# A change to a kernel

A Trainium2 kernel in raw Bass. Each change is traced through the code before it is run; then its result is given, and at the end why.

## The inputs

From the reference program:

~~~python
D_MODEL = 2048
BATCH = 1
SEQ = 256
DEPTH = 1
CTX_LEN = 256
GRID_W = 64
ATTN_HEADS = 8
ATTN_HEAD_DIM = 64
ATTN_VALUE_DIM = 2 * ATTN_HEAD_DIM
ATTN_WIDTH = ATTN_HEADS * ATTN_VALUE_DIM
QK_WIDTH = 2 * ATTN_HEADS * ATTN_HEAD_DIM
ROPE_THETA = 10000.0
Q_BLOCK = 128
POOL_WINDOWS = (2, 4, 8, 16)
POOL_GROUPS = len(POOL_WINDOWS)
POOL_WIDTH = D_MODEL // 2
POOL_GROUP_DIM = POOL_WIDTH // POOL_GROUPS
N_BRANCHES = 2
D_FF = 4 * D_MODEL
EPS = 1e-6
Q_OFF = 0
K_OFF = Q_OFF + QK_WIDTH
V_OFF = K_OFF + QK_WIDTH
P_OFF = V_OFF + ATTN_WIDTH
G_OFF = P_OFF + POOL_WIDTH
IN_WIDTH = G_OFF + N_BRANCHES * D_MODEL
DEPTH_2 = 2
N_MIXERS = 3
HEAD_DIM = 64
ROPE_DIM = HEAD_DIM // 4
ROPE_THETA_2 = 500000.0
NORM_EPS = 1e-5
A_HEADS = D_MODEL // HEAD_DIM
A_KV_HEADS = A_HEADS // 8
A_GROUP = A_HEADS // A_KV_HEADS
A_WIDTH = A_HEADS * HEAD_DIM
A_KV_WIDTH = A_KV_HEADS * HEAD_DIM
A_IN = 2 * A_WIDTH + 2 * A_KV_WIDTH
A_WINDOW = 128
A_QBLOCK = 128
B_HEADS = D_MODEL // HEAD_DIM
def setup_inputs(seed=0):
    out = dict(first_inputs(seed))
    for name, value in second_inputs(seed + 1).items():
        if name != "x":
            out[name + "_2"] = value
    return out
def setup_inputs(seed=0):
    import zlib
    import numpy as np
    out = dict(_drawn_inputs(seed))
    spreads = {}
    factors = {'q_norm_w': 4.414,
     'k_norm_w': 3.638,
     'lambda_q1': 8.0,
     'lambda_q2': 3.935,
     'norm_w_2': 8.0,
     'final_norm_w_2': 2.784,
     'a_sinks_2': 8.0,
     'b_cmp_k_pos_2': 8.0,
     'b_cmp_k_w1_2': 3.632,
     'b_cmp_k_w2_2': 3.637,
     'b_cmp_v_pos_2': 6.603}
    for name, (base, spread) in spreads.items():
        noise = np.random.default_rng([zlib.crc32(name.encode()), seed]).standard_normal(out[name].shape)
        drawn = base * np.exp(spread * noise) if base else spread * noise
        out[name] = __import__('jax').numpy.asarray(drawn.astype(out[name].dtype))
    for name, factor in factors.items():
        out[name] = (out[name] * factor).astype(out[name].dtype)
    return out
~~~

## The kernel

This version passes the check below. Parts that the changes do not touch are left out, as marked.

~~~python
from contextlib import ExitStack
import concourse.bass as bass
import concourse.mybir as mybir
import numpy as np
F32, F32R, I32 = mybir.dt.float32, mybir.dt.float32r, mybir.dt.int32
ACT = mybir.ActivationFunctionType
ALU = mybir.AluOpType
AX = mybir.AxisListType
P = 128
D = 2048
KT = D // P
NW = 512
UK = 4
L = 256
# ... lines 15 to 19 left out
HD = 64
# ... lines 21 to 26 left out
PHASES = [("front", 32, 48), ("att", 32, 8), ("up", 16, 8), ("wo", 16, 4),
          ("mlp", 128, 48), ("a_in", 20, 5), ("a_z", 16, 4), ("a_out", 16, 4), ("b_att", 29, 8), ("b_z", 16, 4),
          ("b_out", 16, 4)]
UNIT, GROUP = {}, {}
UNITS = _g = 0
for _name, _nu, _ng in PHASES:
    UNIT[_name], GROUP[_name] = UNITS, _g
    UNITS, _g = UNITS + _nu, _g + _ng
FRONT = [("u", 0), ("u", 1), ("k", 0), ("k", 1), ("q", 0), ("q", 1), ("v", 0), ("v", 1)]
FRONT_COLS = {"q": 0, "k": W1, "v": 2 * W1, "u": 3 * W1}
# ... lines 37 to 47 stand in the diff
for _u in range(UNITS):
    LOADS += ["plain"] + CONDITIONS_LOADED.get(_u, 0) * ["mod"]
LOAD_OF_UNIT = [n for n, kind in enumerate(LOADS) if kind == "plain"]
LOAD_OF_COND = [n for n, kind in enumerate(LOADS) if kind == "mod"]
BUILDS = [("front", 16), ("mix", 8), ("mlp", 8), ("hidden", 32),
          ("a", 8), ("b", 8)]
BUILD = {}
_b = 0
for _name, _nb in BUILDS:
    BUILD[_name] = _b
    _b += _nb
RMS = {"rows": 0, "att1": 1, "mlp": 25, "a": 26, "b": 27, "final": 28}
# ... lines 60 to 72 left out
def plus(base, step, i):
    return base if i is None else base + step * i
def dit_kernel(nc, a, out):
    ctx = ExitStack()
    sb = lambda n, s, d=F32: ctx.enter_context(nc.sbuf_tensor(n, s, d))
    sem = lambda n: ctx.enter_context(nc.semaphore(n))
    v3 = lambda ap, n: ap.rearrange("p (t n) -> p t n", n=n)
    raw = sb("raw", [P, 4, UK, NW])
    whi = sb("whi", [P, 2, UK, NW], F32R)
    wlo = sb("wlo", [P, 2, UK, NW], F32R)
# ... lines 83 to 86 left out
    qkv = sb("qkv", [P, 10240])
    with nc.sbuf_tensor("front", [P, 8192], F32), nc.sbuf_tensor("ghi", [P, KT, L], F32R) as ghi, \
# ... lines 89 to 101 left out
    sel = sb("sel", [P, P + 2])
# ... lines 103 to 121 left out
    qk6 = v3(qkv[:, 0:6144], W1)
    v1 = v3(qkv[:, 6144:10240], W1)
# ... lines 124 to 128 left out
    cflat = sb("cflat", [P, 2 * KT + 30])
    cvec = cflat[:, 0:2 * KT].rearrange("p (k c) -> p k c", c=2)
# ... lines 131 to 138 left out
    slabT = rows[:, 2304:3072]
    orow, osq = v3(rows[:, 3840:4096], VD), rows[:, 3200:3328]
    modrow2 = rows[:, 3328:3840]
    upa, upb = v3(res[:, 0:1024], NW), v3(res[:, 1024:2048], NW)
    yacc = v3(big[:, 0:4096], D)
    gated_out = v3(qkv[:, 0:1024], NW)
# ... lines 145 to 151 stand in the diff
    causal, windowed = tab[:, 0:384], tab[:, 384:640]
    cmp_mask, cmp_any = tab[:, 640:670], tab[:, 670:672]
    norm, norm_q, norm_half = (silu_c[:, 0, 8 + T * n:8 + T * n + T] for n in range(3))
    sq_part = silu_c[:, 1, 8:16].rearrange("p (t n) -> p t n", t=T)
    mean_o, rstd_o = silu_c[:, 0, 14:15], silu_c[:, 0, 15:16]
    rope_t = [qkv[:, 9472 + 128 * n:9472 + 128 * (n + 1)] for n in range(4)]
    kv_a = v3(qkv[:, 0:1024], NW)
    items = lambda x, n: x.rearrange("p (c u n) -> p c u n", c=2, u=2)[:, :, :, 0:n]
    queries_of = lambda x: x.rearrange("p (g t j n) -> p g t j n", g=KVG, t=T, j=4)
    kT_a, qT_a = qkv[:, 1024:2048], qkv[:, 2048:6144]
    kv6 = v3(qkv[:, 0:3072], 1536)
    qT_b, kTs, kTw = qkv[:, 3072:7168], qkv[:, 7168:8192], qkv[:, 8192:9216]
# ... lines 164 to 168 left out
    ATTN["a"].update(
        qT=queries_of(qT_a), kT=(kT_a, kT_a), gate=qkv[:, 6144:7168], half=4 * [qkv[:, 7168:8192]], norm=qkv[:, 9216:9472],
        norm_w=qkv[:, 7168:7424].rearrange("p (t n) -> p t n", t=T),
        prob=[rows[:, 1040 * n:1040 * (n + 1)] for n in range(2)], probT=(rows[:, 2080:3104], qkv[:, 8192:9216]),
# ... lines 173 to 175 left out
    ATTN["b"].update(
        qT=queries_of(qT_b), kT=(kTs, kTw), gate=qkv[:, 9216:10240], half=half_b, norm=tab[:, 384:640],
# ... lines 178 to 185 left out
    w2c = qkv[:, 9216:9472].rearrange("p (w k n) -> p w k n", w=2, k=2)
    hx, hy, hz = (z2[0:60, 0, 256 * n:256 * (n + 1)] for n in range(3))
    hT, hT_wide = v3(z2[:, 0, 768:888], 60), v3(z2[:, 1, 0:960], 480)
    gT = qkv[:, 9984:10240]
# ... lines 190 to 192 left out
    fin_w, fin_junk = qkv[:, 3072:5120], v3(qkv[:, 5120:9216], D)
    acc = ctx.enter_context(nc.psum_tensor("acc", [P, 4, NW], F32))
    turn = ctx.enter_context(nc.psum_tensor("turn", [P, 2, NW], F32))
    aux = ctx.enter_context(nc.psum_tensor("aux", [P, 2, NW], F32))
    aux_flat = aux[:, :, :].rearrange("p b n -> p (b n)")
    turn_flat = turn[:, :, :].rearrange("p b n -> p (b n)")
    raw_in = [sem(f"raw_in{i}") for i in range(4)]
    hi_ready, lo_ready = sem("hi_ready"), sem("lo_ready")
    units_used, cond_used, shared_done = sem("units_used"), sem("cond_used"), sem("shared_done")
# ... lines 202 to 209 left out
    modcol_ready, modcol_taken = sem("modcol_ready"), sem("modcol_taken")
    modrow_ready, bias_in, c_in, rows_in = sem("modrow_ready"), sem("bias_in"), sem("c_in"), sem("rows_in")
# ... lines 212 to 218 left out
    cond_summed, ones_set = sem("cond_summed"), sem("ones_set")
# ... lines 220 to 242 left out
    def front_done(eng, p):
        (quarter, n) = divmod(p, 12)
        b, rows = FRONT_PRODUCTS[n]
        if FRONT[b][0] in "kv" and rows == 0:
            before = [c for c, r in FRONT_PRODUCTS[:n] if r == 0 and FRONT[c][0] in "kv"]
            eng.wait_ge(shared_done, 4 * quarter + len(before) + 1)
        else:
            eng.wait_ge(units_used, 2 * (8 * quarter + b) + 2)
    def chained(eng, signal):
        count = [0, 0]
        def link(ins, i=None):
            count[0] += 1
            ins.then_inc(signal, 1)
            eng.wait_ge(signal, plus(count[0], count[1], i))
        def looped(per, turns):
            count[1] = per
            start = count[0]
            def end():
                assert count[0] - start == per, (count[0] - start, per)
                count[0], count[1] = start + per * turns, 0
            return end
        return link, looped
    block = ctx.enter_context(nc.Block())
    @block.sync
    def _(sp):
        count = {"load": 0, "plain": 0, "mod": 0}
        def load(kind, src, narrow=False):
            n = count["load"]
            assert LOADS[n] == kind
            count["load"], count[kind] = n + 1, count[kind] + 1
            if n >= 4:
# ... lines 274 to 283 stand in the diff
            c = count["mod"]
# ... lines 285 to 291 stand in the diff
            load("mod", a["w_mod"][k * 512:(k + 1) * 512, c0:c0 + NW])
        def load_unit(src, narrow=False):
            u = count["plain"]
            load("plain", src, narrow)
            for _ in range(CONDITIONS_LOADED.get(u, 0)):
# ... lines 297 to 304 left out
        for _ in range(CONDITIONS_FIRST):
# ... lines 306 to 313 left out
        for j in range(4):
            for k in range(4):
                up = (a["w_b_up"], a["w_a_up"])[k // 2]
                load_unit(up[(k % 2) * 512:(k % 2 + 1) * 512, j * NW:(j + 1) * NW])
# ... lines 318 to 337 left out
        for half in range(2):
            for t, through in enumerate((final_act, final_dve)):
                cols = slice(half * W1, (half + 1) * W1)
                sp.wait_ge(through, half + 1)
                sp.dma_start(out[t * P:(t + 1) * P, cols], rows3[:, t, cols]).then_inc(out_sent, 16)
        sp.wait_ge(out_sent, 64)
    @block.gpsimd
    def _(pool):
# ... lines 346 to 385 left out
        pool.wait_ge(modcol_taken, 1 + CONDITIONS1 + 8)
        pool.memset(ones, 1.0).then_inc(ones_set, 1)
# ... lines 388 to 390 left out
        pool.wait_ge(acc_freed, GROUP["wo"])
# ... lines 392 to 423 left out
    def _(act):
        for signal in (head_sq, exp1):
            act.sem_inc(signal, 1)
        link, looped = chained(act, act_chain)
        def split_halves(first, n, i=None, per=0, loads=0):
            loads = loads or per
            for k, half in ((h // 2, h % 2) for h in range(first, first + n)):
                if k < UNITS:
                    n = LOAD_OF_UNIT[k]
                    if half == 0:
                        act.wait_ge(raw_in[n % 4], plus(16 * (n // 4 + 1), 4 * loads, i))
                    if k >= 2:
                        act.wait_ge(units_used, plus(2 * k - 3 + half, 2 * per, i))
                    on = slice(half * UK // 2, (half + 1) * UK // 2)
                    act.activation(whi[:, k % 2, on], raw[:, n % 4, on], ACT.Copy).then_inc(hi_ready, 1)
        def split(u, n, i=None, per=0, loads=0):
            split_halves(2 * u, 2 * n, i, per, loads)
# ... lines 441 to 444 left out
        def build(g, k, dst, scale=None, shift=None, i=None, per=0):
            bank = turn[:, g % 2, :]
            act.wait_ge(turned, plus(g + 1, per, i))
            out2 = dst[:, k:k + 2, :].rearrange("p k n -> p (k n)")
            if scale is None:
                act.activation(out2, bank, ACT.Copy).then_inc(hi_rounded, 1)
# ... lines 451 to 454 left out
            else:
# ... lines 456 to 461 left out
                act.activation(out2, mtmp[:, g % 2, :], ACT.Copy).then_inc(hi_rounded, 1)
# ... lines 463 to 467 left out
        act.activation(cols1[:, :], aux[:, 0, 0:P], ACT.Copy).then_inc(cols_ready, 1)
# ... lines 469 to 475 left out
        def copy_front_condition(m):
            act.wait_ge(cond_used, 4 * m + 4)
            act.wait_ge(modcol_ready, 1 + m)
            act.activation(modrow1, aux[:, 0, :], ACT.Copy).then_inc(modrow_ready, 1)
        def front_build(n):
# ... lines 481 to 489 left out
            for c in range(2):
                kt = 4 * quarter + 2 * pair + c
# ... lines 492 to 494 left out
            act.activation(dst.rearrange("p k n -> p (k n)"), mtmp[:, n % 2, :], ACT.Copy).then_inc(hi_rounded, 1)
        def take_product(p):
            front_done(act, p)
            act.activation(front_destination(p), banks(p), ACT.Copy).then_inc(acc_freed, 1)
        copy_front_condition(0)
        act.wait_ge(setup_turned, 2)
        act.activation(cols2[:, :], turn[:, 0, 0:V_END], ACT.Copy).then_inc(cols_ready, 1)
# ... lines 502 to 534 left out
        u0, g0 = UNIT["att"], GROUP["att"]
# ... lines 536 to 541 left out
        def copy_head(h):
            act.wait_ge(head_turned, h + 1)
            act.activation(heads[:, h, :], aux[:, 1, 256:512], ACT.Copy, scale=cols2[:, V_SUBLN:V_SUBLN + 1]).then_inc(headT_ready, 1)
        def round_up(g):
            src = dT[:, 2 * g:2 * g + 2, :] if g < 4 else heads[:, 2 * g - 8:2 * g - 6, :]
            act.wait_ge(units_used, 2 * (UNIT["up"] - 4 + 2 * (g // 4) + 1) + 2)
# ... lines 548 to 551 left out
            act.activation(xhi[:, 2 * g:2 * g + 2, :], src, ACT.Copy).then_inc(up_hi, 1)
        for h in range(HEADS1):
            act.wait_ge(slab_turned, 1 + (h + 1))
            act.activation(slabT, aux_flat[:, 0:768], ACT.Copy).then_inc(slabT_ready, 1)
# ... lines 556 to 561 left out
            def copy_probs(t):
                act.wait_ge(attn_turned, plus(t + 1, T, h))
                act.activation(probT, aux[:, 0, :], ACT.Copy).then_inc(attnT_ready, 1)
            def copy_output(t):
                act.wait_ge(head_out, plus(t + 1, T, h))
                act.activation(orow[:, t, :], aux[:, 1, 0:VD], ACT.Copy).then_inc(head_sq, 1)
# ... lines 568 to 584 left out
            act.wait_ge(modcol_ready, 1 + plus(CONDITIONS1, 1, h))
            act.wait_ge(cond_used, plus(COND["att"] + 4, 4, h))
            act.activation(modrow2, acc[:, 2, :], ACT.Copy).then_inc(modrow_ready, 1)
            copy_output(1)
            split(u0 + 5, 1, h, 4, 8)
        for g in range(4, 7):
# ... lines 591 to 600 stand in the diff
        u0 = UNIT["up"]
        for i in range(4):
# ... lines 603 to 611 stand in the diff
            for t in range(T):
                act.activation(junk[:, t, cols], res3[:, t, cols], ACT.Square, accum_out=sq_part[:, t, n:n + 1])\
                   .then_inc(sumsq_ready, 1)
        for n in range(4):
            split(UNIT["wo"] + 4 * n + 2, 1)
            if n == 0:
                build_mix(3)
            split(UNIT["wo"] + 4 * n + 3, 3)
            squares(n, GROUP["wo"] + n, rows3)
        act.wait_ge(rstd_ready, RMS["mlp"] + 1)
        for n in range(4):
            cols = slice(n * NW, (n + 1) * NW)
            act.activation(rows3[:, 0, cols], res3[:, 0, cols], ACT.Copy, scale=rstd[:, 0:1]).then_inc(normed_act, 1)
        for g in range(8):
            build(BUILD["mlp"] + g, 2 * g, xhi, lambda k: scale_x[:, k:k + 1], lambda k: shift_x[:, k:k + 1])
        def quarter(e, u0, b0, loads=16):
# ... lines 628 to 662 left out
        def copy_turned(name):
            act.wait_ge(flat_turned, FLAT[name] + 1)
            act.activation(FLAT_TO[name], turn_flat, ACT.Copy).then_inc(flat_copied, 1)
        def copy_norm(n, at):
            act.wait_ge(norm_turned, n + 1)
            act.activation(at["norm"], aux[:, 1, 0:L], ACT.Copy).then_inc(norm_copied, 1)
        u0 = UNIT["a_in"]
        for g in range(5):
# ... lines 671 to 683 left out
            if g == 0:
                act.wait_ge(norm_ready, 1)
                scaled(kv_a, banks(0), ACT.Copy, norm).then_inc(acc_freed, 1)
            else:
                scaled(q2[:, :, (g - 1) * NW:g * NW], banks(g), ACT.Copy, norm_q).then_inc(acc_freed, 1)
        def attention(name):
# ... lines 690 to 707 left out
            def copy_probs(q):
# ... lines 709 to 712 left out
                act.activation(at["probT"][q % 2][:, 0:2 * keys], turn[:, 0, 0:2 * keys], ACT.Copy).then_inc(probsT_ready[0], 1)
            def gate_tanhs(g):
                act.wait_ge(acc_freed, GROUP[at["z"]] + g + 1)
                act.wait_ge(taken, r0 + 2 * g)
                act.activation(at["gate"], at["half"][g], ACT.Tanh).then_inc(gate_tanh, 1)
            def outputs(n):
                g, t = divmod(n, T)
                act.wait_ge(taken, r0 + n + 1)
                act.activation(ghi[:, 4 * g:4 * g + 4, t * P:(t + 1) * P], v3(at["o"][n], P), ACT.Copy).then_inc(o_hi, 1)
# ... lines 722 to 747 left out
        u0, g0 = UNIT["b_att"], GROUP["b_att"]
        for n in range(4):
# ... lines 750 to 760 left out
            if n < 3:
                scaled(kv6[:, :, n * NW:(n + 1) * NW], banks(g0 + n), ACT.Copy, norm).then_inc(acc_freed, 1)
            else:
                act.activation(gT, banks(g0 + 3)[:, 0, 0:L], ACT.Copy).then_inc(gT_ready, 1)
        def step(kind, n):
# ... lines 766 to 769 left out
            elif kind == "hidden":
                act.wait_ge(hid_ready, n + 1)
                act.activation(hx, aux[0:60, 0, 0:256], ACT.Copy).then_inc(gelu_x, 1)
                act.wait_ge(gelu_arg, n + 1)
                act.activation(hy, hy, ACT.Tanh, scale=0.7978845608028654).then_inc(gelu_tanh, 1)
            elif kind == "turn_hidden":
                act.wait_ge(hT_turned, n + 1)
                if n == 0:
                    act.activation(hT, v3(aux[:, 1, 0:120], 60), ACT.Copy).then_inc(hT_ready, 1)
# ... lines 779 to 784 left out
            elif kind == "out":
# ... lines 786 to 791 left out
                else:
                    act.activation(v_all, aux[0:HG * NC, 0, 0:256], ACT.Copy).then_inc(cmp_stored, 1)
        for u in range(16):
# ... lines 795 to 800 left out
            if u % 4 == 3:
                group_done(u0 + 13 + u)
                scaled(q2[:, :, u // 4 * NW:(u // 4 + 1) * NW], banks(g0 + u // 4), ACT.Copy, norm_q).then_inc(acc_freed, 1)
# ... lines 804 to 811 left out
        for half in range(2):
            part = rows3[:, 0, half * W1:(half + 1) * W1]
            act.activation(part, part, ACT.Copy, scale=rstd[:, 0:1]).then_inc(final_act, 1)
    @block.vector
    def _(dve):
        dve.sem_inc(modcol_taken, 1)
        link, looped = chained(dve, dve_chain)
        bc = lambda ap, shape: ap.to_broadcast(shape)
        def split_halves(first, n, i=None, per=0):
            for k, half in ((h // 2, h % 2) for h in range(first, first + n)):
                if k < UNITS:
                    on = slice(half * UK // 2, (half + 1) * UK // 2)
                    dve.wait_ge(hi_ready, plus(2 * k + 1 + half, 2 * per, i))
                    dve.tensor_tensor(wlo[:, k % 2, on], raw[:, LOAD_OF_UNIT[k] % 4, on], whi[:, k % 2, on].bitcast(F32), ALU.subtract)\
                       .then_inc(lo_ready, 1)
        def split(u, n, i=None, per=0):
            split_halves(2 * u, 2 * n, i, per)
# ... lines 829 to 832 left out
        def build(g, k, hi, lo, scale=None, shift=False, i=None, per=0):
            dve.wait_ge(hi_rounded, plus(g + 1, per, i))
            bank = turn[:, g % 2, :]
# ... lines 836 to 838 left out
            elif scale is None:
                dve.tensor_tensor(flat(lo), bank, flat(hi).bitcast(F32), ALU.subtract).then_inc(xt_ready, 1)
# ... lines 841 to 845 left out
        def left_operand_of_conditions():
            sc = silu_c[:, :, :].rearrange("p c k -> p k c")
            dve.memset(cflat[:, 2 * KT:], 0.0).then_inc(modw_ready, 1)
            dve.tensor_copy(cvec, sc).then_inc(modw_ready, 1)
        def mean_of_blocks(sums, eps):
            dve.wait_ge(sumsq_ready, sums)
            link(dve.tensor_reduce(mean[:, 0:T], sq_part, AX.X, ALU.add))
            dve.tensor_scalar(mean[:, 0:T], mean[:, 0:T], 1.0 / D, eps, ALU.mult, ALU.add).then_inc(mean_ready, 1)
# ... lines 854 to 856 left out
        dve.tensor_scalar(mean[:, 0:4], lam[:, 4:8], 1.0 / D, EPS1, ALU.mult, ALU.add).then_inc(mean_ready, 1)
# ... lines 858 to 862 left out
        def take_front_condition(m):
            quarter, shift = divmod(m, 2)
            at = (0 if shift else 32) + 8 * quarter
            dve.wait_ge(modcol_ready, 1 + m + 1)
            dve.tensor_copy(modcol[:, at:at + 8], aux[:, 1, 0:8]).then_inc(modcol_taken, 1)
            if shift:
                k0, k1 = 4 * quarter, 4 * quarter + 4
                dve.wait_ge(modcol_taken, 1 + m + 1)
# ... lines 871 to 883 left out
        def add_product(p):
# ... lines 885 to 887 left out
            dve.tensor_tensor(dst, banks(p), dst, ALU.add).then_inc(acc_freed, 1)
        def tables():
# ... lines 890 to 914 left out
            dve.tensor_scalar(angk, angk, -1.0, float(np.float32(np.pi / 2)), ALU.mult, ALU.add).then_inc(sin_arg, 1)
        halves = lambda x: x.rearrange("p s (c f two d) -> p s c f two d", c=2, f=2, two=2)
        pairs_of = lambda x: x.rearrange("p s (c d) -> p s c d", c=2)
        def mean_squares(h, i):
# ... lines 919 to 921 left out
            dve.tensor_scalar(mean[:, 0:12], mean[:, 0:12], 1.0 / HD, EPS1, ALU.mult, ALU.add).then_inc(mean_ready, 1)
        def prepare(h, i, root):
# ... lines 924 to 934 left out
            dve.tensor_tensor(slab, slab, slab2, ALU.add).then_inc(slab_ready, 1)
# ... lines 936 to 968 left out
        u0 = UNIT["att"]
# ... lines 970 to 973 left out
        def head(h, i, last=False):
# ... lines 975 to 983 left out
            def output(t):
                root = RMS["att1"] + (2 if last else 3) + t
                dve.wait_ge(head_sq, 1 + (plus(t + 1, T, h)))
                link(dve.tensor_tensor_reduce(out=osq, in0=orow[:, t, :], in1=orow[:, t, :], scale=1.0, scalar=0.0, op0=ALU.mult,
                                              op1=ALU.add, accum_out=mean_o), i)
                dve.tensor_scalar(mean_o, mean_o, 1.0 / VD, EPS1, ALU.mult, ALU.add).then_inc(mean_ready, 1)
# ... lines 990 to 1012 left out
            dve.wait_ge(modcol_ready, 1 + plus(CONDITIONS1 + 1, 1, h))
            dve.tensor_copy(modcol[:, bass.ds(h * 8, 8)], acc[:, 3, 0:8]).then_inc(modcol_taken, 1)
# ... lines 1015 to 1021 left out
        dve.wait_ge(modcol_taken, 1 + CONDITIONS1 + 8)
        link(dve.tensor_tensor(scale_x[:, :], mc[:, 0, 16:32], cols1[:, 64:80], ALU.add))
        link(dve.scalar_tensor_tensor(scale_x[:, :], scale_x[:, :], 1.0, cols2[:, V_NORM2:V_NORM2 + KT], ALU.add, ALU.mult))
        dve.tensor_tensor(shift_x[:, :], mc[:, 0, 0:16], cols1[:, 48:64], ALU.add).then_inc(cond_ready, 1)
        low_up(7)
        def add_condition(b):
            if b == 0:
                dve.wait_ge(bias_in, 32)
            dve.wait_ge(modcol_ready, 1 + CONDITIONS1 + 8 + b + 1)
            part = (ga_b, gm_b)[b // 4][:, (b % 4) * NW:(b % 4 + 1) * NW]
            dve.tensor_tensor(part, aux[:, 1 if b < 4 else b % 2, :], part, ALU.add).then_inc(modcol_taken, 1)
# ... lines 1033 to 1038 stand in the diff
            ga = (slice(D + i * NW, D + (i + 1) * NW), slice(i * NW, (i + 1) * NW))
            def gated_sum(n, dst):
# ... lines 1041 to 1066 stand in the diff
            dve.tensor_tensor(res3[:, :, cols], res3[:, :, cols], gated_out, ALU.add).then_inc(acc_freed, 1)
            if n < 3:
                split_halves(2 * (u0 + 5) + 1, 1)
        mean_of_blocks(4 + 4 * T, EPS1)
        dve.wait_ge(rstd_ready, RMS["mlp"] + 1)
        for n in range(4):
            cols = slice(n * NW, (n + 1) * NW)
            dve.tensor_scalar(rows3[:, 1, cols], res3[:, 1, cols], rstd[:, 1:2], None, ALU.mult).then_inc(normed, 1)
        split(UNIT["mlp"] + 1, 1)
        for g in range(8):
            build(BUILD["mlp"] + g, 2 * g, xhi, xlo, shift=True)
# ... lines 1078 to 1112 stand in the diff
            split(u0 + 9, 1, e, 16)
# ... lines 1114 to 1126 stand in the diff
                split(u0 + 11 + 2 * n, 1, e, 16)
                group_done(u0 + 9 + 2 * n, e, 16)
                cols = slice(n * NW, (n + 1) * NW)
                part = yacc[:, :, cols]
# ... lines 1131 to 1138 stand in the diff
                    link(dve.tensor_tensor(part, part, bc(gm_b[:, cols].unsqueeze(1), [P, T, NW]), ALU.mult))
                    dve.tensor_tensor(res3[:, :, cols], res3[:, :, cols], part, ALU.add).then_inc(res_done, 1)
        def norms(n, root):
            dve.wait_ge(sumsq_ready, 4 + 4 * T + T * n)
            dve.tensor_scalar(mean[:, 0:T], lam[:, 6:8], 1.0 / D, EPS2, ALU.mult, ALU.add).then_inc(mean_ready, 1)
            dve.wait_ge(rstd_ready, root + 1)
# ... lines 1145 to 1147 left out
        with dve.Fori(0, 4) as e:
            end = looped(12, 4)
            quarter(e, UNIT["mlp"], GROUP["mlp"], BUILD["hidden"], 0, conditions=True)
            end()
        with dve.Fori(0, 3) as e:
            quarter(e, UNIT["mlp"] + 4 * 16, GROUP["mlp"] + 4 * 6, BUILD["hidden"] + 4 * 4, 8)
        quarter(None, UNIT["mlp"] + 7 * 16, GROUP["mlp"] + 7 * 6, BUILD["hidden"] + 7 * 4, 14, last=True)
# ... lines 1155 to 1159 left out
        def rotate(x, n_heads, i=None):
# ... lines 1161 to 1168 left out
            ins = dve.tensor_tensor(x2, tmp[2], tmp[3], ALU.add)
# ... lines 1170 to 1190 left out
        def attention(name):
# ... lines 1192 to 1199 left out
                dve.tensor_tensor(v3(at["half"][g], L), acc[:, 2:4, :].rearrange("p b (c n) -> p (b c) n", c=2),
                                  bc(at["norm"].unsqueeze(1), [P, 4, L]), ALU.mult).then_inc(acc_freed, 1)
# ... lines 1202 to 1220 left out
            def weigh(q):
# ... lines 1222 to 1224 left out
                total = s8[:, q % 2, 0:4]
# ... lines 1226 to 1232 left out
                dve.tensor_tensor(x, x, bc(total.unsqueeze(2), [P, 4, keys]), ALU.mult).then_inc(weighed, 1)
# ... lines 1234 to 1239 left out
            def outputs(n):
# ... lines 1241 to 1246 left out
                dve.tensor_tensor(v3(at["o"][n], P), v3(aux[:, n % 2, :], P), gate3[:, :, t * P:(t + 1) * P], ALU.mult)                   .then_inc(taken, 1)
            def outputs_low(n):
                g, t = divmod(n, T)
                tiles, tok = slice(4 * g, 4 * g + 4), slice(t * P, (t + 1) * P)
                dve.wait_ge(o_hi, r0 + n + 1)
                dve.tensor_tensor(glo[:, tiles, tok], v3(at["o"][n], P), ghi[:, tiles, tok].bitcast(F32), ALU.subtract)                   .then_inc(gated, 1)
            heads_cmp = lambda x: x.rearrange("p (h n) -> p h n", h=HG)
            def compressed_maxima(n):
# ... lines 1255 to 1257 left out
                if n >= 1:
                    dve.tensor_copy(cmp_pT, aux[0:HG * NC, n % 2, P:2 * P]).then_inc(cmp_pT_ready, 1)
# ... lines 1260 to 1274 left out
            for q in range(ns + 4):
# ... lines 1276 to 1290 left out
                elif name == "b" and q == ns:
                    dve.wait_ge(cmp_scored, ROUNDS + 1)
                    dve.tensor_copy(cmp_pT, aux[0:HG * NC, 0, P:2 * P]).then_inc(cmp_pT_ready, 1)
# ... lines 1294 to 1303 left out
        def add_output(name, n):
            part = res3[:, :, n * NW:(n + 1) * NW]
            dve.tensor_tensor(part, banks(GROUP[name] + n), part, ALU.add).then_inc(acc_freed, 1)
# ... lines 1307 to 1379 left out
        for half in range(2):
# ... lines 1381 to 1383 left out
    def _(pe):
        for signal, n in ((modcol_ready, 1), (slab_turned, 1)):
            pe.sem_inc(signal, n)
        def multiply(u, k, k_units, bank0, k_first=0, hi=xhi, lo=xlo, i=None, per=0, tiles=range(UK), used=True, tile=lambda kt: kt):
            for kk in tiles:
                if kk % 2 == 0:
                    pe.wait_ge(lo_ready, plus(2 * u + 1 + kk // 2, 2 * per, i))
                kt = k_first + UK * k + kk
                w_hi, w_lo = whi[:, u % 2, kk], wlo[:, u % 2, kk]
                for t in range(T):
                    bank = acc[:, bank0 + t, :]
# ... lines 1395 to 1402 left out
        def product(u0, g, k_units, k_first=0, hi=xhi, lo=xlo, built=None, i=None, per=0, g_count=0, g_per=0):
# ... lines 1404 to 1409 left out
        def condition(c, k, bank, i=None, per=0, loads=0):
            n = LOAD_OF_COND[c]
            pe.wait_ge(raw_in[n % 4], plus(16 * (n // 4 + 1), 4 * loads, i))
            for kk in range(UK):
                kt = UK * k + kk
                mm = pe.matmul(bank[32 * kk:32 * (kk + 1), :], cflat[:, 2 * kt:2 * kt + 32], raw[:, n % 4, kk],
                               start=k == 0, stop=k == 3, tile_position=(0, 32 * kk))
            mm.then_inc(cond_used, 1)
        def front_condition(c):
            if c % 4 == 0:
                pe.wait_ge(modrow_ready, c // 4)
            condition(COND["front"] + c, c % 4, aux[:, 0, :])
        def front_columns(m):
            pe.wait_ge(modrow_ready, m + 1)
            pe.wait_ge(modcol_taken, 1 + m)
            for s in range(4):
                mm = pe.matmul(aux[:, 1, 2 * s:2 * s + 2], modrow1[:, s * P:(s + 1) * P], sel[:, P:P + 2], start=True, stop=True)
            mm.then_inc(modcol_ready, 1)
        def front_rows(n):
# ... lines 1429 to 1431 left out
            for k in range(2):
                for t in range(T):
                    kt = 4 * quarter + 2 * pair + k
# ... lines 1435 to 1470 left out
        pe.transpose(aux[:, 0, 0:P], vec1, ident[:, :]).then_inc(setup_turned, 1)
# ... lines 1472 to 1522 left out
        u0, g0 = UNIT["att"], GROUP["att"]
# ... lines 1524 to 1530 left out
        def pool_product(g):
            if g == 0:
                pe.wait_ge(pool_in, 32)
            pe.wait_ge(modcol_taken, 1 + CONDITIONS1 + g)
# ... lines 1535 to 1539 left out
        for h in range(HEADS1):
# ... lines 1541 to 1551 left out
            def turn_probs(t):
                pe.wait_ge(attn1, plus(t + 1, T, h))
                for k in range(4):
                    mm = pe.transpose(aux[:, 0, k * P:(k + 1) * P], prob[:, 0, k * P:(k + 1) * P], ident[:, :])
                mm.then_inc(attn_turned, 1)
            def output(t):
# ... lines 1558 to 1561 left out
                for k in range(4):
                    mm = pe.matmul(aux[:, 1, 0:VD], probT[:, k * P:(k + 1) * P], v1[:, k, h * VD:(h + 1) * VD],
# ... lines 1564 to 1585 left out
            pe.wait_ge(modrow_ready, plus(CONDITIONS1 + 1, 1, h))
            pe.wait_ge(modcol_taken, 1 + plus(CONDITIONS1, 1, h))
            if h < 4:
                pe.wait_ge(y_ready, h + 1)
            for s in range(4):
                mm = pe.matmul(acc[:, 3, 2 * s:2 * s + 2], modrow2[:, s * P:(s + 1) * P], sel[:, P:P + 2],
                               start=True, stop=True)
# ... lines 1593 to 1606 stand in the diff
        for i in range(4):
            for k in range(4):
                if k % 2 == 0:
                    pe.wait_ge(acc_freed, g0 + 2 * i + k // 2 - 1)
# ... lines 1611 to 1623 stand in the diff
            for k in range(4):
                if n == 0:
                    built("mix")(k)
# ... lines 1627 to 1645 stand in the diff
                          ready=lambda g: pe.wait_ge(squared, plus(s0 + g // 2 + 1, 2, e)))
            if first:
                first_group("mlp", "mlp", rows3, ready=normed_rows)
            else:
                product(u0, 0, 4, built=built("mlp"), i=e, per=16, g_count=g0, g_per=6)
            pe.wait_ge(acc_freed, plus(g0, 6, e))
            for k in range(4):
                multiply(u0 + 4 + k, k, 4, 2, i=e, per=16)
                if last and k in (0, 3):
                    for b in (4, 5) if k == 0 else (6, 7):
                        sum_rows(b)
# ... lines 1657 to 1660 left out
            for tiles in ((0, 1, 2), (3,)):
                multiply(u0 + 8, 0, 2, 0, 0, hhi, hlo, e, 16, tiles=tiles)
                if tiles[0] == 0:
# ... lines 1664 to 1692 left out
        u0, g0 = UNIT["a_in"], GROUP["a_in"]
# ... lines 1694 to 1706 left out
        def multiply_gate(u, k, tiles):
            for kk in tiles:
                if kk % 2 == 0:
                    pe.wait_ge(lo_ready, 2 * u + 1 + kk // 2)
                kt = UK * k + kk
                for c in range(4):
                    bank = acc[:, 2 + c // 2, c % 2 * L:(c % 2 + 1) * L]
# ... lines 1714 to 1721 left out
        def multiply_out(name, i, tiles=range(UK)):
            n, k = OUT_ORDER[i]
            multiply(UNIT[name] + i, k, 4, 2 * ((GROUP[name] + n) % 2), 0, ghi, glo, tiles=tiles)
        def attention(name):
# ... lines 1726 to 1728 left out
            def fill(half):
                u, part = divmod(half, 2)
                tiles = (0, 1) if part == 0 else (2, 3)
# ... lines 1732 to 1788 left out
            def compressed(n):
                bank = aux[:, (n + 1) % 2, :]
# ... lines 1791 to 1854 left out
        u0, g1 = UNIT["b_att"], GROUP["b_att"]
# ... lines 1856 to 1867 left out
        for kt in range(KT):
            if kt % 8 == 0:
                pe.wait_ge(lo_ready, 2 * u + 1 + kt // 8)
# ... lines 1871 to 1927 left out
def shape_constants():
    f = np.float32
    sel = np.zeros((P, P + 2), f)
# ... lines 1931 to 1940 left out
    half = HD // 2
# ... lines 1942 to 1947 left out
        for tiles in (slice(0, 2), slice(2, 4)):
# ... lines 1949 to 1991 left out
~~~

## The check

Each version is built for the chip and then run in the instruction-level simulator with its race detector on. The run must end, and the outputs must be finite and agree with the reference within bounds. A version can fail by a data race, a semaphore race, a deadlock, NaN or inf, wrong values, a read of memory that it has not written, or a refusal by the build. The simulator fills memory that was never written with NaN and refuses most reads of bytes that still belong to an earlier tile.

## Change 1, to the kernel above

~~~diff
--- before.py
+++ after.py
@@ -37,11 +37,14 @@
 FRONT_CONDITIONS = (1, 1, 2, 2, 2, 0, 0, 0)
 FRONT_PRODUCTS = [(b, rows) for b, (name, _) in enumerate(FRONT) for rows in range(2 if name in "kv" else 1)]
 CONDITIONS1 = 8
-COND = {"front": 0, "att": 32, "up": 64, "mlp": 80}
+COND = {"front": 0, "att": 32, "sums": 64, "mlp": 80}
 CONDITIONS_FIRST = 8
-CONDITIONS_AT = [n for _ in range(3) for n in FRONT_CONDITIONS] + 8 * [0] + 48 * [1]
-CONDITIONS_MLP = (4, 8, 10, 12)
+CONDITIONS_AT = [n for _ in range(3) for n in FRONT_CONDITIONS] + 8 * [0] + 32 * [1]
+CONDITIONS_UP, CONDITIONS_WO, CONDITIONS_MLP = (1, 3, 5, 7, 9, 11, 13, 15), (0, 2, 4, 6, 7, 9, 11, 12), (4, 6, 11, 13)
 CONDITIONS_LOADED = {u + 2: n for u, n in enumerate(CONDITIONS_AT)}
+for _name, _at in (("up", CONDITIONS_UP), ("wo", CONDITIONS_WO)):
+    for _i in _at:
+        CONDITIONS_LOADED[UNIT[_name] + _i] = CONDITIONS_LOADED.get(UNIT[_name] + _i, 0) + 1
 for _e in range(4):
     CONDITIONS_LOADED.update({UNIT["mlp"] + 16 * _e + _i: 1 for _i in CONDITIONS_MLP})
 LOADS = CONDITIONS_FIRST * ["mod"]
@@ -145,7 +148,7 @@
     cond_sum, ones = qkv[:, 4096:6144], qkv[:, 8704:8832]
     mix_tile = lambda kt: 2 * (kt // 4) + kt % 2 + 8 * (kt % 4 // 2)
     ga_b, gm_b = qkv[:, 4096:6144], qkv[:, 6144:8192]
-    modrow3 = qkv[:, 8192:8704]
+    gate_sum = (qkv[:, 8192:8704], qkv[:, 8832:9344])
     hid = v3(rows[:, 0:2048], W1)
     q2, z2 = v3(big[:, 0:4096], D), v3(big[:, 4096:8192], D)
     kdup = z2[:, 0, 1024:2048].rearrange("p (t g n) -> p t g n", t=T, g=KVG)
@@ -274,10 +277,10 @@
                 before = LOADS[0:n - 3]
                 if before[-1] == "plain":
                     sp.wait_ge(lo_ready, 2 * before.count("plain"))
-                elif before.count("mod") <= COND["mlp"]:
+                elif before.count("mod") <= COND["sums"]:
                     sp.wait_ge(cond_used, before.count("mod"))
                 else:
-                    sp.wait_ge(cond_summed, before.count("mod") - COND["mlp"])
+                    sp.wait_ge(cond_summed, before.count("mod") - COND["sums"])
             to = raw[:, n % 4].rearrange("p k (c n) -> p (k c) n", n=P) if narrow else raw[:, n % 4]
             sp.dma_start(to, src.rearrange("(k p) n -> p k n", p=P)).then_inc(raw_in[n % 4], 16)
         def load_condition():
@@ -285,7 +288,7 @@
             k, b = c % 4, c // 4
             if c < COND["att"]:
                 c0 = (0 if b % 2 else D) + b // 2 * NW
-            elif c < COND["up"]:
+            elif c < COND["sums"]:
                 c0 = 3 * D + (b - 8) * NW
             else:
                 c0 = (2 * D, 5 * D)[(b - 16) // 4] + b % 4 * NW
@@ -591,10 +594,6 @@
             round_up(g)
         copy_head(7)
         round_up(7)
-        def copy_condition(b):
-            act.wait_ge(cond_used, COND["up"] + 4 * b + 4)
-            act.wait_ge(modcol_ready, 1 + CONDITIONS1 + 8 + b)
-            act.activation(modrow3, aux[:, 0, :], ACT.Copy).then_inc(modrow_ready, 1)
         def build_mix(i):
             for g in (2 * i, 2 * i + 1):
                 build(BUILD["mix"] + g, mix_tile(2 * g), ghi, lambda k: 0.5)
@@ -603,9 +602,7 @@
             split(u0 + 4 * i + 2, 2)
             if i:
                 build_mix(i - 1)
-            split(u0 + 4 * i + 4, 1)
-            copy_condition(i)
-            split(u0 + 4 * i + 5, 1)
+            split(u0 + 4 * i + 4, 2)
         def squares(n, group, junk):
             act.wait_ge(acc_freed, group + 1)
             cols = slice(n * NW, (n + 1) * NW)
@@ -1033,6 +1030,26 @@
         def build_mix(i):
             for g in (2 * i, 2 * i + 1):
                 build(BUILD["mix"] + g, mix_tile(2 * g), ghi, glo, lambda k: 0.5)
+        def sum_rows(total, c, k, tiles, i=None):
+            n = LOAD_OF_COND[c]
+            if tiles[0] == 0:
+                dve.wait_ge(raw_in[n % 4], plus(16 * (n // 4 + 1), 80, i))
+            for kk in tiles:
+                kt = UK * k + kk
+                x = cflat[:, 2 * kt:2 * kt + 1]
+                if kt == 0:
+                    ins = dve.tensor_scalar(total, raw[:, n % 4, kk], x, None, ALU.mult)
+                else:
+                    ins = dve.scalar_tensor_tensor(total, raw[:, n % 4, kk], x, total, ALU.mult, ALU.add)
+                if kk < UK - 1:
+                    link(ins, i)
+            if tiles[-1] == UK - 1:
+                ins.then_inc(cond_summed, 1)
+                dve.wait_ge(cond_summed, plus(c - COND["sums"] + 1, 4, i))
+        def split_and_sum(u, c):
+            for half in range(2):
+                split_halves(2 * u + half, 1)
+                sum_rows(gate_sum[c // 4 % 2], COND["sums"] + c, c % 4, (2 * half, 2 * half + 1))
         for i in range(4):
             u0 = UNIT["up"] + 4 * i
             cols = slice(i * NW, (i + 1) * NW)
@@ -1041,26 +1058,36 @@
                 for t in range(T):
                     ins = dve.scalar_tensor_tensor(dst[:, t, :], gates[:, t, ga[n]], 1.0, acc[:, 2 * n + t, :], ALU.add, ALU.mult)
                 return ins
-            split(u0 + 2, 2)
+            split_and_sum(u0 + 2, 2 * i)
+            split(u0 + 3, 1)
             gated_sum(0, upa).then_inc(acc_freed, 1)
             if i > 0:
-                add_condition(i - 1)
                 build_mix(i - 1)
-            split(u0 + 4, 1)
+            split_and_sum(u0 + 4, 2 * i + 1)
             group_done(u0 + 3)
             link(gated_sum(1, upb))
             dve.tensor_tensor(rows3[:, :, cols], upa, upb, ALU.add).then_inc(acc_freed, 1)
             split(u0 + 5, 1)
         dve.wait_ge(x_in, 16)
+        SUMMED_WITH = {1: 8, 3: 9, 5: 10, 7: 11, 8: 12, 10: 13, 12: 14, 13: 15}
         for n in range(4):
             u0 = UNIT["wo"] + 4 * n
-            split_halves(2 * (u0 + 2), 2)
+            def block(i):
+                if i in SUMMED_WITH:
+                    split_and_sum(UNIT["wo"] + i, SUMMED_WITH[i])
+                else:
+                    split(UNIT["wo"] + i, 1)
+            block(4 * n + 2)
             if n == 0:
                 build_mix(3)
-            split_halves(2 * (u0 + 3), 5 if n < 3 else 4)
-            if n == 0:
-                add_condition(3)
-            dve.wait_ge(modcol_taken, 1 + CONDITIONS1 + 12)
+            block(4 * n + 3)
+            if n < 3:
+                block(4 * n + 4)
+                split_halves(2 * (u0 + 5), 1)
+            else:
+                split_halves(2 * (u0 + 4), 2)
+            add_condition(n)
+            dve.wait_ge(modcol_taken, 1 + CONDITIONS1 + 8 + n + 1)
             group_done(u0 + 3)
             cols = slice(n * NW, (n + 1) * NW)
             link(dve.tensor_tensor(gated_out, banks(n), bc(ga_b[:, cols].unsqueeze(1), [P, T, NW]), ALU.mult))
@@ -1078,35 +1105,25 @@
         norm_a = lambda k: cols2[:, V_NORM_A + k:V_NORM_A + k + 1]
         norm_b = lambda k: cols2[:, V_NORM_B + k:V_NORM_B + k + 1]
         def quarter(e, u0, g0, b0, s0, last=False, conditions=False):
-            def sum_condition(k):
-                n = LOAD_OF_COND[COND["mlp"] + k]
-                total = cond_sum[:, bass.ds(e * NW, NW)]
-                dve.wait_ge(raw_in[n % 4], plus(16 * (n // 4 + 1), 80, e))
-                for kk in range(UK):
-                    kt = UK * k + kk
-                    c = cflat[:, 2 * kt:2 * kt + 1]
-                    if kt == 0:
-                        ins = dve.tensor_scalar(total, raw[:, n % 4, kk], c, None, ALU.mult)
-                    else:
-                        ins = dve.scalar_tensor_tensor(total, raw[:, n % 4, kk], c, total, ALU.mult, ALU.add)
-                    if kk < UK - 1:
-                        link(ins, e)
-                ins.then_inc(cond_summed, 1)
-                dve.wait_ge(cond_summed, plus(k + 1, 4, e))
+            def split_with_condition(u, k):
+                for half in range(2):
+                    split_halves(2 * u + half, 1, e, 16)
+                    if conditions:
+                        sum_rows(cond_sum[:, bass.ds(e * NW, NW)], COND["mlp"] + k, k, (2 * half, 2 * half + 1), e)
             def square(n):
                 dve.wait_ge(acc_freed, plus(g0 + n + 1, 6, e))
                 part = hid[:, :, n * NW:(n + 1) * NW]
                 dve.tensor_tensor(part, part, part, ALU.mult).then_inc(squared, 1)
             def hidden(g):
                 build(b0 + g, 2 * g, hhi, hlo, i=e, per=4)
-            split(u0 + 2, 4, e, 16)
+            split(u0 + 2, 3, e, 16)
+            split_with_condition(u0 + 5, 0)
             square(0)
-            if conditions:
-                sum_condition(0)
             if last:
                 add_condition(4)
                 add_condition(5)
-            split(u0 + 6, 2, e, 16)
+            split(u0 + 6, 1, e, 16)
+            split_with_condition(u0 + 7, 1)
             hidden(0)
             split(u0 + 8, 1, e, 16)
             hidden(1)
@@ -1114,13 +1131,14 @@
             square(1)
             hidden(2)
             hidden(3)
-            if conditions:
-                sum_condition(1)
             if last:
                 add_condition(6)
                 add_condition(7)
             for n in range(4):
-                split(u0 + 10 + 2 * n, 1, e, 16)
+                if n in (1, 2):
+                    split_with_condition(u0 + 10 + 2 * n, n + 1)
+                else:
+                    split(u0 + 10 + 2 * n, 1, e, 16)
                 if last and n:
                     for g in (2 * n - 2, 2 * n - 1):
                         build(BUILD["a"] + g, 2 * g, xhi, xlo, norm_a)
@@ -1131,8 +1149,6 @@
                 if n == 0:
                     dve.wait_ge(zeroed, 1)
                 dve.tensor_tensor(part, banks(n), part, ALU.add).then_inc(acc_freed, 1)
-                if conditions and n < 2:
-                    sum_condition(2 + n)
                 if last:
                     dve.wait_ge(modcol_taken, 1 + CONDITIONS1 + 16)
                     dve.wait_ge(acc_freed, g0 + 2 + n + 1)
@@ -1593,14 +1609,13 @@
             mm.then_inc(modcol_ready, 1)
         pe.wait_ge(acc_freed, GROUP["up"])
         u0, g0 = UNIT["up"], GROUP["up"]
-        def condition_of_sum(b, k):
-            if k == 0:
-                pe.wait_ge(modrow_ready, CONDITIONS1 + 8 + b)
-            condition(COND["up"] + 4 * b + k, k, aux[:, 0, :])
-        def spread_condition(b):
-            pe.wait_ge(modrow_ready, CONDITIONS1 + 8 + b + 1)
+        def sum_rows(b):
+            if b == 0:
+                pe.wait_ge(ones_set, 1)
+            pe.wait_ge(cond_summed, 4 * b + 4 if b < 4 else 32)
             pe.wait_ge(modcol_taken, 1 + CONDITIONS1 + 8 + b)
-            pe.matmul(aux[:, 1, :], sel[:, 0:P], modrow3, start=True, stop=True).then_inc(modcol_ready, 1)
+            total, bank = (gate_sum[b % 2], 1) if b < 4 else (cond_sum[:, (b - 4) * NW:(b - 3) * NW], b % 2)
+            pe.matmul(aux[:, bank, :], ones, total, start=True, stop=True).then_inc(modcol_ready, 1)
         def turn_mix(i):
             pe.wait_ge(acc_freed, GROUP["up"] + 2 * i + 2)
             turn_rows("mix", rows3, (2 * i, 2 * i + 1))
@@ -1611,13 +1626,12 @@
                 if i == 0:
                     pe.wait_ge(up_ready, 2 * k + 2)
                 multiply(u0 + 4 * i + k, k % 2, 2, 2 * (k // 2), 8 * (k // 2))
-                if i > 0 and k == 0:
-                    spread_condition(i - 1)
                 if i > 0 and k == 1:
                     turn_mix(i - 1)
                 if i == 0 and k == 0:
                     turn_head(HEADS1 - 1)
-                condition_of_sum(i, k)
+                if (i, k) == (3, 0):
+                    sum_rows(0)
         u0, g0 = UNIT["wo"], GROUP["wo"]
         for n in range(4):
             pe.wait_ge(acc_freed, g0 + n - 1)
@@ -1627,19 +1641,13 @@
                 multiply(u0 + 4 * n + k, k, 4, 2 * ((g0 + n) % 2), 0, ghi, glo, tile=mix_tile)
                 if n == 0 and k == 0:
                     turn_mix(3)
-                if k == 0 and n == 0:
-                    spread_condition(3)
+                if k == 3 and n == 0 or k == 1 and n > 1:
+                    sum_rows(max(n, 1))
         pe.wait_ge(cond_ready, 5)
         def normed_rows(g):
             pe.wait_ge(normed_act, g // 2 + 1)
             pe.wait_ge(normed, 4 + g // 2 + 1)
         u0, g0 = UNIT["mlp"], GROUP["mlp"]
-        def sum_rows(b):
-            if b == 4:
-                pe.wait_ge(ones_set, 1)
-                pe.wait_ge(cond_summed, 16)
-            pe.wait_ge(modcol_taken, 1 + CONDITIONS1 + 8 + b - 1)
-            pe.matmul(aux[:, b % 2, :], ones, cond_sum[:, (b - 4) * NW:(b - 3) * NW], start=True, stop=True).then_inc(modcol_ready, 1)
         def quarter(e, u0, g0, b0, s0, first=False, last=False):
             def hidden(pairs):
                 turn_rows(b0, hid, pairs, i=e, per=4,
~~~

### Trace

1. Hunks in order.
- Tables: `COND["sums"]` = 64 replaces "up". `CONDITIONS_AT` keeps 32 trailing ones, and `CONDITIONS_UP`, `CONDITIONS_WO` and a new `CONDITIONS_MLP` place the other loads in the `raw` ring.
- `modrow3` becomes `gate_sum`, at qkv 8192:8704 and 8832:9344.
- SP: the slot release changes from `cond_used` to `cond_summed` above 64 conditions.
- SP: the column choice is renamed.
- ACT: `copy_condition` is removed, with its `modrow_ready` increments; the splits are merged.
- DVE: `sum_rows`, `split_and_sum`, `SUMMED_WITH` and `block` are added, and `add_condition(n)` moves into each wo group.
- DVE mlp: sums go through `split_with_condition` in halves.
- PE: `condition_of_sum` and `spread_condition` are removed; `sum_rows(b)` covers b = 0..7 into aux bank 1 or b % 2.

2. Condition counts. Units: up starts at 32+32 = 64, wo at 80, mlp at 96. The conditions are 8 first, then 24 at units 2..25, then 32 at units 34..65, which gives c = 0..63. The up list adds units 65, 67, ..., 79 (c = 64..71). The wo list adds units 80, 82, 84, 86, 87, 89, 91, 92 (c = 72..79). The mlp list adds 16 (c = 80..95). Unit 65 carries two, c63 and c64. `COND["mlp"]` = 80 agrees, so the load tables are consistent.

3. Load order, with mN a condition and uN a unit: u64 m62 u65 m63 m64 u66 u67 m65 u68 u69 m66 u70 ... u79 m71 u80 m72 u81 u82 m73 u83 u84 m74 u85 u86 m75 u87 m76 u88 ... The ring has four slots, and `before = LOADS[0:n - 3]` makes load n wait for the release of load n-4. A condition numbered m (m ≥ 64) is released at `cond_summed` ≥ m - 63.

4. The up phase on DVE. At i = 0, `split_and_sum(u0 + 2, 2 * i)` is unit 66 with c64. Each half splits half a unit, then sums two tiles. Is m64 loaded by then? It sits before u66 and its slot comes from u64, whose low half is done. `cond_summed` reaches 1 and the wait asks 64 - 64 + 1 = 1. Unit 67 follows, then unit 68 with c65 (value 2). u68 takes m64's slot, which is released. Trip i = 1: unit 70 with c66, unit 72 with c67, value 4. Trip i = 3: unit 78 with c70, unit 80 with c71, value 8, and then `split(u0 + 5, 1)` with u0 = 76 splits unit 81 and sums nothing. Eight sums for c64..c71 close this phase.

5. Operands of the new instruction. `tensor_scalar(total, raw[...], x, None, ALU.mult)` and the `scalar_tensor_tensor` form have their inputs and output in SBUF, and x is a [P, 1] scalar, which the vector-engine page allows. They are the removed `sum_condition` form with another total. Within one condition kk = 0, 1, 2 go through `link`, and kk = 3 increments `cond_summed` and is waited on, so every read of `total` follows a completed write. The Trainium skill warns that DVE program order alone does not make such a read safe; here the waits do.

6. `gate_sum` bytes. They lie in the region of `v1`. Head 7's output reads `v1`, then comes `copy_head(7)`, `round_up(7)`, and DVE's `low_up(7)` precedes this phase. The body of `low_up` is left out, so that order is likely rather than shown. `ones` at 8704:8832 lies between the two sums and does not overlap either. `ga_b`, at 4096:6144, is clear of both.

7. The wo phase on DVE: which blocks are called? `SUMMED_WITH = {1: 8, 3: 9, 5: 10, 7: 11, 8: 12, 10: 13, 12: 14, 13: 15}`. The calls by n:
- n = 0: `block(2)`, `block(3)`, `block(4)`, then `split_halves(2 * (u0 + 5), 1)`, half of unit 85.
- n = 1: blocks 6, 7, 8, then half of unit 89.
- n = 2: blocks 10, 11, 12, then half of unit 93.
- n = 3: blocks 14, 15, then unit 96.
Keys met: 3, 7, 8, 10, 12. Keys never met: 1, 5, 13. Unit 81 (key 1) was split by the plain `split(u0 + 5, 1)` of up's last trip. Units 85 and 93 (keys 5 and 13) are split by plain `split_halves` calls, the second half after the `res3` addition. Is there another caller for c = 8, 10 or 15? The wo loop is printed in full across the diff and the tail, and it has none. The up loop passes only 2i and 2i+1, at most 7. So m72, m74 and m79 have no consumer.

8. Consequence, followed through. m72 is released only when `cond_summed` reaches 9. The value is 8 after up. Four loads after m72 stands u83 (m72, u81, u82, m73, u83). SP therefore executes `sp.wait_ge(cond_summed, 73 - 64)`, that is 9, before loading u83. DVE passes `block(2)`, which is unit 82 and was already loaded, and `build_mix(3)`, then enters `block(3)`, which is `split_and_sum(83, 9)`. Its first line, through `split_halves(166, 1)`, waits on `hi_ready` for unit 83. ACT's `split_halves` for unit 83 first waits on `raw_in` for that load. The load has not been issued. The loop is SP on `cond_summed`, DVE on ACT, ACT on SP.

9. Could anything else raise `cond_summed`? The printed increments are in `sum_rows` on DVE alone, and every further sum stands behind `block(3)` in DVE's program order. Even with u83 in place, c9 would bring the value to 9 while its own wait asks `plus(c - COND["sums"] + 1, ...)` = 10, so DVE would stop there too. The hang does not depend on timing.

10. PE side up to that point. `sum_rows(0)` at (i, k) = (3, 0) waits for `ones_set` ≥ 1, `cond_summed` ≥ 4 and `modcol_taken` ≥ 17. The value 4 arrives with unit 72, before DVE needs PE's unit 76, so it passes. It writes aux bank 1. `turn_head(HEADS1 - 1)`, issued at i = 0, and ACT's `copy_head(7)` finish well before that. In n = 0 of wo, PE stops at unit 83 on `lo_ready`, which precedes `sum_rows(1)`.

11. Removed waits. `modrow_ready` was used by `condition_of_sum` and `spread_condition`, and both left together with `copy_condition`, so no printed wait is stranded. In mlp, three links per condition times four conditions is 12, so `looped(12, 4)` holds. There the sums go with units 5, 7, 12, 14, one after each load at 4, 6, 11, 13, and all are called. This matches the pattern that wo misses.

12. `def block(i)` shadows the outer `block` only inside the DVE function; the tensor decorator uses the outer name, so nothing breaks at build.

13. Weighing. Three conditions are loaded but never summed, and the first starves the ring at unit 83 on every schedule. Possible overlaps around `gate_sum` rest on unseen lines and show no fault in printed ones. The forecast is a hang early in the wo phase.

Verdict before the run: it deadlocks (chance of passing: 3 in 100).

### Result

The version deadlocked.

~~~text
DeadlockException: Deadlock detected!
simulate(): machine quiescent with 48 timeline(s) still parked — deadlock:
  core 0 I-10767: parked on SemWait { wait: SyncWait { sync_type: semaphore, id: 105, ant_name: Some("lo_ready"), wait_mode: sem_ge_imm, wait_value: Some(167), wait_reg: None }, receive_overhead_ns: 29 }
  core 0 I-107
~~~

## Trying a fix

Steps 7 and 8 found it. The message's `lo_ready` value 167 is 2 * 83 + 1, PE's wait for unit 83's first half; the text is cut there. Keys 1, 5 and 13 need callers; separately, `sum_rows(7)` waits on `add_condition(6)`, which needs later PE work.

~~~diff
--- before.py
+++ after.py
@@ -1047,6 +1047,6 @@
                 ins.then_inc(cond_summed, 1)
                 dve.wait_ge(cond_summed, plus(c - COND["sums"] + 1, 4, i))
-        def split_and_sum(u, c):
-            for half in range(2):
+        def split_and_sum(u, c, parts=(0, 1)):
+            for half in parts:
                 split_halves(2 * u + half, 1)
                 sum_rows(gate_sum[c // 4 % 2], COND["sums"] + c, c % 4, (2 * half, 2 * half + 1))
@@ -1068,14 +1068,17 @@
             link(gated_sum(1, upb))
             dve.tensor_tensor(rows3[:, :, cols], upa, upb, ALU.add).then_inc(acc_freed, 1)
-            split(u0 + 5, 1)
+            if i < 3:
+                split(u0 + 5, 1)
+            else:
+                split_and_sum(u0 + 5, 8)
         dve.wait_ge(x_in, 16)
         SUMMED_WITH = {1: 8, 3: 9, 5: 10, 7: 11, 8: 12, 10: 13, 12: 14, 13: 15}
         for n in range(4):
             u0 = UNIT["wo"] + 4 * n
-            def block(i):
+            def block(i, parts=(0, 1)):
                 if i in SUMMED_WITH:
-                    split_and_sum(UNIT["wo"] + i, SUMMED_WITH[i])
+                    split_and_sum(UNIT["wo"] + i, SUMMED_WITH[i], parts)
                 else:
-                    split(UNIT["wo"] + i, 1)
+                    split_halves(2 * (UNIT["wo"] + i) + parts[0], len(parts))
             block(4 * n + 2)
             if n == 0:
@@ -1084,5 +1087,5 @@
             if n < 3:
                 block(4 * n + 4)
-                split_halves(2 * (u0 + 5), 1)
+                block(4 * n + 5, (0,))
             else:
                 split_halves(2 * (u0 + 4), 2)
@@ -1094,5 +1097,5 @@
             dve.tensor_tensor(res3[:, :, cols], res3[:, :, cols], gated_out, ALU.add).then_inc(acc_freed, 1)
             if n < 3:
-                split_halves(2 * (u0 + 5) + 1, 1)
+                block(4 * n + 5, (1,))
         mean_of_blocks(4 + 4 * T, EPS1)
         dve.wait_ge(rstd_ready, RMS["mlp"] + 1)
@@ -1614,5 +1617,5 @@
                 pe.wait_ge(ones_set, 1)
             pe.wait_ge(cond_summed, 4 * b + 4 if b < 4 else 32)
-            pe.wait_ge(modcol_taken, 1 + CONDITIONS1 + 8 + b)
+            pe.wait_ge(modcol_taken, 1 + CONDITIONS1 + 8 + (b if b < 4 else b - 1))
             total, bank = (gate_sum[b % 2], 1) if b < 4 else (cond_sum[:, (b - 4) * NW:(b - 3) * NW], b % 2)
             pe.matmul(aux[:, bank, :], ones, total, start=True, stop=True).then_inc(modcol_ready, 1)
~~~

Units 81, 85 and 93 now sum c = 8, 10 and 15, so `cond_summed` reaches 16 and every ring slot is released. Sums 4 to 7 alternate banks, so b - 1 suffices; waiting for b stalls `sum_rows(7)` before the turn that `hidden(2)` needs. `gate_sum[0]` is rewritten only after `sum_rows(0)`, because unit 81's split follows unit 79's first half. Left-out users of `qkv` remain the main risk. Chance of passing: 83 in 100.

The patched version passed the check.

The pass confirms that the cycle at unit 83 is gone, in the simulator; the patched version was not run on a chip. It cures the fault by giving the three unused keys their sums, and keeps the placement of the loads. Sums 10 and 15 are now divided by the `res3` addition. No run tested the `b - 1` hunk alone, and its stall partly rests on left-out PE and ACT lines, though the text around the patch states it flatly.

## Why change 1 failed

The rule comes from the code: a ring slot is refilled only after its consumer has signalled, so each load's consumer must run before any work that needs the refilled slot. Before the change, PE consumed the up conditions itself and `cond_used` released their slots. The debugging page counts unsatisfiable semaphore waits among the causes of a hang, so a chip would hang too (not run).

The trace in hindsight. The forecast was right, and deciding steps 7 and 8 hold. The trace missed that `sum_rows(b)` for b of 4 and more waits for one more `modcol_taken` than the old code, which asked `1 + CONDITIONS1 + 8 + b - 1`. Step 6 leaned on the left-out body of `low_up` and said so. The first result could not test the `gate_sum` overlap in the wo phase or the mlp sums, which lie after the stop; the patched version ran through them without a reported race.

To carry over. When a change moves ring loads and their consumers through a table keyed by unit, list the units that really reach the lookup and compare them with the keys, then check that each load's consumer runs before anything that needs the refilled slot.
